# A change to a kernel

A Trainium2 kernel in raw Bass. Each change is traced through the code before it is run; then its result is given, and at the end why.

## The inputs

From the reference program:

~~~python
D_MODEL = 1024
BATCH = 1
SEQ = 512
DEPTH = 2
DEC_BATCH = 8
DEC_SEQ = 4
PAST_LEN = 4096
PAGE_SIZE = 128
MIX_WIDTH = D_MODEL
HEAD_DIM = 64
A_HEADS = 4
A_WIDTH = A_HEADS * HEAD_DIM
A_CHUNK = 128
B_GROUPS = 4
B_WIDTH = MIX_WIDTH // 4
CONV_W = 3
C_HEADS = 8
C_WIDTH = C_HEADS * HEAD_DIM
RET_CHUNK = 128
ROPE_BASE = 10000.0
D_FF = -(-8 * D_MODEL // (3 * 256)) * 256
IN_COLS = 2 * A_WIDTH + 3 * B_WIDTH + 4 * C_WIDTH
EPS = 1e-6
kernel_name = 'hybrid_gmlp_shortconv_retention_step'
_drawn_inputs = setup_inputs
def setup_inputs(seed: int = 0) -> dict:
    key = jax.random.key(seed)
    ks = jax.random.split(key, 24)
    nrm = jax.random.normal
    f32 = jnp.float32
    return {
        'x_prompt': nrm(ks[0], (BATCH, SEQ, D_MODEL), f32),
        'x_sample': nrm(ks[1], (DEC_BATCH, DEC_SEQ, D_MODEL), f32),
        'state_ret': nrm(ks[2], (DEPTH, DEC_BATCH, C_HEADS, HEAD_DIM, HEAD_DIM), f32),
        'state_conv': nrm(ks[3], (DEPTH, DEC_BATCH, CONV_W - 1, B_WIDTH), f32),
        'w_in': nrm(ks[4], (DEPTH, D_MODEL, IN_COLS), f32) * D_MODEL ** -0.5,
        'w_out': nrm(ks[5], (DEPTH, MIX_WIDTH, D_MODEL), f32) * MIX_WIDTH ** -0.5,
        'w_s': nrm(ks[6], (DEPTH, A_HEADS, A_CHUNK, A_CHUNK), f32) * A_CHUNK ** -0.5,
        'b_s': 1.0 + 0.1 * nrm(ks[7], (DEPTH, A_HEADS, A_CHUNK), f32),
        'ln_g': 1.0 + 0.05 * nrm(ks[8], (DEPTH, A_WIDTH), f32),
        'ln_b': 0.02 * nrm(ks[9], (DEPTH, A_WIDTH), f32),
        'conv_w': nrm(ks[10], (DEPTH, CONV_W, B_WIDTH), f32) * CONV_W ** -0.5,
        'g_pre_mix': 1.0 + 0.05 * nrm(ks[11], (DEPTH, D_MODEL), f32),
        'g_post_mix': 1.0 + 0.05 * nrm(ks[12], (DEPTH, D_MODEL), f32),
        'g_pre_ffn': 1.0 + 0.05 * nrm(ks[13], (DEPTH, D_MODEL), f32),
        'g_post_ffn': 1.0 + 0.05 * nrm(ks[14], (DEPTH, D_MODEL), f32),
        'w_gate': nrm(ks[15], (DEPTH, D_MODEL, D_FF), f32) * D_MODEL ** -0.5,
        'w_up': nrm(ks[16], (DEPTH, D_MODEL, D_FF), f32) * D_MODEL ** -0.5,
        'w_down': nrm(ks[17], (DEPTH, D_FF, D_MODEL), f32) * D_FF ** -0.5,
    }
def setup_inputs(seed=0):
    import zlib
    import numpy as np
    out = dict(_drawn_inputs(seed))
    spreads = {}
    factors = {'ln_b': 2.877}
    for name, (base, spread) in spreads.items():
        noise = np.random.default_rng([zlib.crc32(name.encode()), seed]).standard_normal(out[name].shape)
        drawn = base * np.exp(spread * noise) if base else spread * noise
        out[name] = __import__('jax').numpy.asarray(drawn.astype(out[name].dtype))
    for name, factor in factors.items():
        out[name] = (out[name] * factor).astype(out[name].dtype)
    return out
~~~

## The kernel

This version passes the check below. Parts that the changes do not touch are left out, as marked.

~~~python
from contextlib import ExitStack
import numpy as np
import concourse.bass as bass
from concourse import mybir
F32 = mybir.dt.float32
F32R = mybir.dt.float32r
ACT = mybir.ActivationFunctionType
ALU = mybir.AluOpType
P = 128
DEPTH, D, FF = 2, 1024, 2816
SEQ, DB, DS = 512, 8, 4
NS = DB * DS
T = SEQ + NS
H2 = T // 2
CH = 128
NC = SEQ // CH
HEADS, HD, AHEADS = 8, 64, 4
HP = HEADS // 2
AW = BW = 256
INC = 3328
KT = D // P
FT = FF // P
EPS = 1e-6
K01, K23, V01, V23, Q01, Q23, AV, AU, BB, BC, BX, G01, G23 = range(13)
WIN_COLUMNS = [7, 8, 9, 10, 5, 6, 1, 0, 2, 3, 4, 11, 12]
N_WIN = 2 * len(WIN_COLUMNS)
N_WOUT = 8
N_FFN = 4 * (FF // 256)
DOWN = [(pair, sum(ks[:i]), nk)
        for pair, ks in enumerate(3 * [[4, 4, 4, 4, 4, 2]] + [[2, 2, 2, 2, 4, 4, 4, 2]])
        for i, nk in enumerate(ks)]
# ... lines 32 to 34 left out
UNITS = DOWN0 + N_DOWN
RING = 4
# ... lines 37 to 43 stand in the diff
    23: ["attend_s", "norm_o3"], 24: ["norm_o4", "state_s0"], 25: ["state_s1"],
# ... lines 45 to 50 stand in the diff
C_ID, C_BLK, C_CDEC, C_CDECS, C_KDEC, C_KDECS, C_BMASK, C_REP, C_SEL = 0, 128, 256, 260, 264, 272, 280, 288, 320
N_CONST = 576
T_DM, T_DMS, T_COS, T_SIN, T_QD, T_TRIL, T_TRILS = 0, 1024, 1280, 1824, 2368, 3008, 3136
N_TAB = 3168
def tables():
# ... lines 56 to 77 left out
    order = sorted(range(HEADS), key=by_parity)
# ... lines 79 to 83 left out
    half = HD // 2
# ... lines 85 to 100 left out
        self.sem, self.per, self.n = sem, per_layer, 0
    def at(self, layer, n):
        return layer * self.per + n
# ... lines 104 to 109 left out
def build(nc, x_prompt, x_sample, state_ret, state_conv, w_in, w_out, w_s, b_s, ln_g, ln_b, conv_w,
          g_pre_mix, g_post_mix, g_pre_ffn, g_post_ffn, w_gate, w_up, w_down, const, table,
          y_prompt, y_sample, ret_prompt, ret_sample, conv_prompt, conv_sample, chunkv_sample):
    ctx = ExitStack()
    with ctx:
        at = [(nc.sbuf_base + 31) // 32 * 32]
        def sb(name, shape, dt=F32, where=None):
            size = 4 * int(np.prod(shape[1:]))
            if where is None:
                where = at[0]
                at[0] += (size + 31) // 32 * 32
            buf = nc.alloc_sbuf_tensor_at(name, shape, dt, offset=where)
            place[name] = where
            return buf
# ... lines 124 to 133 stand in the diff
        acc = sb("acc", [P, 2, T])
        E = [sb(f"evac{i}", [P, 2, T]) for i in range(2)]
        h_hi = sb("h_hi", [P, KT, T], F32R)
        h_lo = sb("h_lo", [P, KT, T], F32R)
        y = sb("y", [P, KT, T], F32, place["h_hi"])
# ... lines 139 to 142 left out
        f_hi = sb("f_hi", [P, FT, T], F32R)
        f_lo = sb("f_lo", [P, FT, T], F32R)
        ffn_end = at[0]
        at[0] = mix0
# ... lines 147 to 149 left out
        qo = sb("qo", [P, HP, T])
        c_lo = sb("c_lo", [P, HP, T], F32R, place["qo"])
        kT = sb("kT", [P, HP, T])
# ... lines 153 to 158 left out
        sg = sb("sg", [P, HP, T])
# ... lines 160 to 168 left out
        vn = sb("vn", [P, NC + 1, AW])
        ln_row = sb("ln_row", [1, 2, AW], F32, place["vn"])
# ... lines 171 to 178 left out
        ln = sb("ln", [P, 2, AW])
# ... lines 180 to 184 left out
        at[0] = mix0
        xrow = sb("xrow", [P, NC + 1, D])
        ident = cst[:, C_ID:C_ID + P]
        ps = ctx.enter_context(nc.psum_tensor("ps", [P, 8, 512], F32))
        def sem(name):
            return ctx.enter_context(nc.semaphore(name))
        def signal(name, per=0):
            return Signal(sem(name), per)
        w_landed = [sem(f"w_landed{s}") for s in range(RING)]
# ... lines 194 to 205 stand in the diff
        stored = signal("stored", 16 * 12)
        prm_ready = signal("prm_ready", 1)
# ... lines 208 to 219 left out
        r_post_made = signal("r_post_made", 2 * 2)
        x_updated = signal("x_updated", 2 * 8)
        win_done, win_out = signal("win_done", N_WIN // 2), signal("win_out", N_WIN)
# ... lines 223 to 242 left out
        silu_g = signal("silu_g", 2)
        c_made, c_hi_made, c_lo_made = signal("c_made", 2), signal("c_hi_made", 2), signal("c_lo_made", 2)
        y_stored = signal("y_stored")
        vec_own = Own(sem("vec_own"), VEC_OWN)
        block = ctx.enter_context(nc.Block())
        def cols(half):
# ... lines 249 to 254 stand in the diff
            e, h = [((1, 0), (0, 0), (1, 1)), ((0, 1), (1, 0), (0, 0))][half][pair - 1]
            return E[e][:, :, cols(h)]
        def alone(eng):
            eng.sem_inc(waits_carried, 1)
        def pair_done(eng, layer, half, done, n, pos, more=0):
            if half == 0:
                eng.wait_ge(done.sem, done.at(layer, n))
            else:
                eng.wait_ge(w_used[pos % RING], USES[pos % RING] * layer + pos // RING + more + 2)
# ... lines 264 to 266 left out
        def _(sp):
            def load(layer, pos, more, src, nk=4):
                s = pos % RING
                sp.wait_ge(w_used[s], USES[s] * layer + pos // RING + more + 1)
                alone(sp)
                sp.dma_start(w_raw[s][:, 0:nk, :], src).then_inc(w_landed[s], 16)
# ... lines 273 to 278 stand in the diff
                        load(l, 2 * i + kh, 0, part(w_in, l, 4 * kh, 4, 256 * c))
                for n, (c, kh) in enumerate(OUT_ORDER):
                    load(l, OUT0 + n, 0, part(w_out, l, 4 * kh, 4, 256 * c))
                with sp.Fori(0, FT // 2) as j:
                    for i, w in enumerate((w_gate, w_up)):
                        for kh in range(2):
# ... lines 285 to 301 stand in the diff
                alone(pool)
                pool.memset(z_p[:, :, 0:2], 0.0).then_inc(z_zeroed.sem, 1)
                def table_in(dst, src):
                    pool.dma_start(dst, src).then_inc(tables_landed.sem, 16)
# ... lines 306 to 315 left out
                def store(dst, src):
                    pool.dma_start(dst, src).then_inc(stored.sem, 16)
# ... lines 318 to 335 left out
                pool.wait_ge(stored.sem, stored.at(l + 1, 0))
        @block.tensor
        def _(pe):
# ... lines 339 to 341 left out
            def unit_half(layer, pos, more, ks, source, group, half, first, last, done=None,
# ... lines 343 to 361 left out
                elif done is not None:
                    mm.then_inc(done.sem, 1)
# ... lines 364 to 383 left out
            def normed_units(layer, norm, pos, dones, out, sum_last=lambda: None):
                for half in range(2):
                    for i in range(4):
# ... lines 387 to 392 left out
                        kh = i % 2
                        unit_half(layer, pos + i, 0, range(4 * kh, 4 * kh + 4), from_h, i // 2, half, kh == 0, kh == 1,
                                  dones[i // 2] if kh else None, h_ready if i < 2 else (lambda k: None))
# ... lines 396 to 398 left out
                            sum_squares(layer, pre_acc, 6 * norm + 3, pre_sum, 6, 0)
                pe.wait_ge(*out)
# ... lines 401 to 416 stand in the diff
                    ins.then_inc(mix_pe.sem, 1)
                    task[0] += 1
                def after(signal, n):
                    pe.wait_ge(signal.sem, signal.at(l, n))
                def setup_weights():
                    pe.wait_ge(tables_landed.sem, tables_landed.at(l, 16 * 13))
                    pe.wait_ge(win_out.sem, win_out.at(l, 4))
                    pe.matmul(ps[:, 5, 0:512], ones[0:1, :], ln_row[:].rearrange("p a c -> p (a c)"),
                              start=True, stop=True)
                    for h in range(AHEADS):
                        tr = transpose(ps[:, 4, P * h:P * h + P], ws_in[:, h, :], ident)
                    task_done(tr)
                def setup_rows():
                    after(spatial_made, 1)
                    for hp in range(2):
                        pe.matmul(ps[:, 7, CH * hp:CH * hp + CH], cst[0:AHEADS, C_SEL + P * hp:C_SEL + P * hp + P],
                                  bs_row[:], start=True, stop=True)
                        transpose(ps[:, 7, 256 + 2 * DB * hp:256 + 2 * DB * (hp + 1)],
                                  sc_in[:, P * hp:P * hp + P], ident[0:2 * DB, 0:2 * DB])
                    first = ws_t[0:DS, :, 0:DS].rearrange("p h (o t) -> p h o t", o=1)
                    task_done(pe.matmul(ps[0:NS, 6, 0:AHEADS * NS].rearrange("p (h b t) -> p h b t", h=AHEADS, t=DS),
                                        cst[0:DS, C_REP:C_REP + NS], over(first, [DS, AHEADS, DB, DS]),
                                        start=True, stop=True))
                def turn(src, bank, dst_c, rows_bank, free):
# ... lines 441 to 449 left out
                def turn_v(hp):
                    def free():
                        pe.wait_ge(win_out.sem, win_out.at(l, 2 * (V01 + hp // 2) + 2))
# ... lines 453 to 457 left out
                def turn_av():
                    pe.wait_ge(win_out.sem, win_out.at(l, 2 * AV + 2))
                    after(v_tok_made, 5)
                    after(k_tok_made, 5)
                    for c in range(NC):
                        for ct in range(2):
                            tr = transpose(ps[:, 6 + c // 2, 256 * (c % 2) + P * ct:256 * (c % 2) + P * ct + P],
                                           E[AV % 2][:, ct, P * c:P * c + P], ident)
                    task_done(tr)
                def turn_av_s():
                    after(probs_made, 1)
                    for ct in range(2):
                        tr = transpose(ps[0:NS, 4, P * ct:P * ct + P], E[AV % 2][:, ct, SEQ:T], ident)
# ... lines 471 to 515 left out
                def attend_s():
# ... lines 517 to 529 left out
                    for ct in range(2):
                        tr = transpose(ps[0:2 + 2 * DB, 5, P * ct:P * ct + P], z_last[:, ct, :], ident)
# ... lines 532 to 587 left out
                for u in range(N_WIN):
                    pair, kh = u // 2, u % 2
                    def before(half, u=u, pair=pair, kh=kh):
                        if kh == 0:
                            pe.wait_ge(win_out.sem, win_out.at(l, 2 * (pair - 1) + half + 1) if pair > 2
                                       else win_out.at(l, half + 1))
                    if u == 0:
                        normed_units(l, 0, 0, (win_done, win_done), (win_out.sem, win_out.at(l, 1)))
# ... lines 596 to 601 left out
                for n, (pair, kh) in enumerate(OUT_ORDER):
# ... lines 603 to 605 left out
                    if n == 0:
                        pe.wait_ge(win_out.sem, win_out.at(l, N_WIN))
# ... lines 608 to 620 left out
                for half in range(2):
                    pe.wait_ge(post_sq.sem, post_sq.at(l, 6 + half) + 1)
                    for n in (6, 7):
                        kh = n - 6
# ... lines 625 to 627 left out
                def ffn_pair(j):
                    for i, (done, out) in enumerate(((gate_done, gate_out), (up_done, up_out))):
                        for kh in range(2):
# ... lines 631 to 633 left out
                            unit(l, FFN0 + 2 * i + kh, j, range(4 * kh, 4 * kh + 4), from_h, i,
                                 kh == 0, kh == 1, done if kh else None, before)
# ... lines 636 to 656 left out
                for half in range(2):
                    for n in range(N_DOWN - DOWN_TAIL, N_DOWN):
# ... lines 659 to 687 stand in the diff
                def pre_half(norm, gain, half, updated, pos):
                    for pair in range(4):
                        updated(pair)
                        for ct in range(2):
                            k = 2 * pair + ct
                            act.activation(h_hi[:, k, cols(half)], x[:, k, cols(half)], ACT.Copy,
                                           scale=prm[:, gain + k:gain + k + 1]).then_inc(h_hi_made.sem, 1)
# ... lines 695 to 697 left out
                            act.wait_ge(pre_acc.sem, pre_acc.at(l, 6 * norm + pair - 1))
                        act.activation(square_room(half, pair), x[:, 2 * pair:2 * pair + 2, cols(half)],
# ... lines 700 to 705 stand in the diff
                                   bias=eps[:, 0:1], scale=1.0 / D).then_inc(pre_root.sem, 1)
                def post_half(norm, pair, gain, pos, half):
# ... lines 708 to 713 left out
                    squares = acc if pair == 0 else E[0]
                    for ct in range(2):
                        k = 2 * pair + ct
                        act.activation(y[:, k, cols(half)], ps[:, 4 * group + 2 * half + ct, 0:H2], ACT.Copy,
                                       scale=prm[:, gain + k:gain + k + 1]).then_inc(y_made.sem, 1)
                    act.activation(squares[:, :, cols(half)], bank_pair(group, half), ACT.Square)\
                       .then_inc(post_sq.sem, 1)
                def post_root_half(norm, half):
                    act.wait_ge(post_sum.sem, post_sum.at(l, 2 * norm + half + 1))
                    act.activation(r_post[:, 0, cols(half)], ps[:, 2 + half, 0:H2], ACT.Sqrt,
                                   bias=eps[:, 0:1], scale=1.0 / D).then_inc(post_root.sem, 1)
# ... lines 725 to 731 left out
                def swap(pair, n):
                    act.wait_ge(win_out.sem, win_out.at(l, 2 * pair + 2))
# ... lines 734 to 739 left out
                def v_tok_out(hp):
# ... lines 741 to 744 left out
                    if hp == HP - 1:
                        act.activation(v_tok[0:NS, NC, :], ps[0:NS, 7, :], ACT.Copy).then_inc(v_tok_made.sem, 1)
                def o_out(c):
# ... lines 748 to 756 left out
                    act.activation(qo[:, :, CH * c:CH * c + m], o, ACT.Copy).then_inc(o_made.sem, 1)
                def o_root(c):
                    after(mix_pe, TASK[f"norm_o{c}"])
                    n = HP * (CH if c < NC else NS)
                    act.activation(rn[:, c % 2].rearrange("p q i -> p (q i)")[:, 0:n], ps[:, 7, 0:n], ACT.Sqrt,
                                   bias=eps[:, 0:1]).then_inc(o_rooted.sem, 1)
# ... lines 763 to 766 left out
                for u in range(2, N_WIN):
# ... lines 768 to 770 left out
                    pair, kh = u // 2, u % 2
# ... lines 772 to 781 left out
                    if u == 14:
                        ln_root(P, slice(0, NC), 1)
                    if u == 15:
                        ln_root(NS, slice(NC, NC + 1), 2)
# ... lines 786 to 789 left out
                    if u == 20:
                        after(a_made, 2)
                        act.activation(ab_hi[:, 0:2, :], a_u[:], ACT.Copy).then_inc(ab_hi_made.sem, 1)
                    if u == 21:
                        after(z_made, 1)
                        act.activation(z_last[:, :, 0:2], z_p[:, :, SEQ:SEQ + 2], ACT.Copy)
                        for ct in range(2):
                            ins = act.activation(z_last[:, ct, 2:].rearrange("p (b w) -> p b w", w=2),
                                                 z_s[:, ct, :, DS:DS + 2], ACT.Copy)
                        ins.then_inc(z_last_made.sem, 1)
                    if u == 23:
                        o_out(NC)
                        after(b_made, 1)
# ... lines 803 to 812 stand in the diff
                for n in range(N_WOUT):
                    split(l, OUT0 + n + LEAD)
# ... lines 815 to 819 left out
                for half in range(2):
                    if half:
                        post_root_half(0, 1)
                    pre_half(1, G_PRE_FFN, half,
                             lambda pair: act.wait_ge(x_updated.sem, x_updated.at(l, 4 * half + pair + 1)), FFN0)
                def ffn_pair(j, first):
# ... lines 826 to 834 left out
                    for half in range(2):
                        act.wait_ge(gate_out.sem, gate_out.at(l, j * 2 + half + 1 + 2))
                        act.activation(E[1][:, :, cols(half)], E[0][:, :, cols(half)], ACT.Silu)\
# ... lines 838 to 841 left out
                    for half in range(2):
                        act.wait_ge(f_made.sem, f_made.at(l, j * 2 + half + 1))
                        act.activation(f_hi[:, bass.ds(j * 2, 2), cols(half)], acc[:, :, cols(half)], ACT.Copy)\
                           .then_inc(f_hi_made.sem, 1)
                after(stored, stored.per)
# ... lines 847 to 852 stand in the diff
                    if k0 + nk == FT:
                        for half in range(2):
                            post_half(1, pair, G_POST_FFN, DOWN0 + n, half)
# ... lines 856 to 872 stand in the diff
            vec.sem_inc(up_out.sem, 2)
            def split(layer, pos, more=0, nk=4):
                s = pos % RING
# ... lines 876 to 884 stand in the diff
                vec_own.n = 0
                def after(signal, n):
# ... lines 887 to 889 left out
                def low_tiles(norm, gain, half, pair):
                    for k in (2 * pair, 2 * pair + 1):
                        vec.wait_ge(h_hi_made.sem, h_hi_made.at(l, 16 * norm + 8 * half + k + 1))
                        vec.scalar_tensor_tensor(h_lo[:, k, cols(half)], x[:, k, cols(half)],
                                                 prm[:, gain + k:gain + k + 1], h_hi[:, k, cols(half)],
# ... lines 895 to 907 left out
                def scaled_out(dst, group, half, out, done, n, pos, more=0):
                    pair_done(vec, l, half, done, n, pos, more)
                    vec.tensor_tensor(dst[:, :, cols(half)], bank_pair(group, half),
                                      over(r_pre[:, :, cols(half)], [P, 2, H2]), ALU.mult).then_inc(out.sem, 1)
                def post_add(norm, pair, half):
                    n = 6 * norm + 2 * (pair - 1) + half
                    vec.wait_ge(post_sq.sem, post_sq.at(l, 8 * norm + 2 * pair + half + 1) + 4)
                    if pair > 1:
                        vec.wait_ge(post_acc.sem, post_acc.at(l, n - 1))
                    vec.tensor_tensor(acc[:, :, cols(half)], acc[:, :, cols(half)], E[0][:, :, cols(half)],
                                      ALU.add).then_inc(post_acc.sem, 1)
                def recip_post(norm, half):
                    vec.wait_ge(post_root.sem, post_root.at(l, 2 * norm + half + 1))
                    vec.reciprocal(r_post[:, 0, cols(half)], r_post[:, 0, cols(half)]).then_inc(r_post_made.sem, 1)
                    vec.wait_ge(r_post_made.sem, r_post_made.at(l, 2 * norm + half + 1))
                    vec.wait_ge(y_made.sem, y_made.at(l, 16 * norm + 14 + 2 * half))
                def update(half, pair):
                    yy = y[:, 2 * pair:2 * pair + 2, cols(half)]
                    xx = x[:, 2 * pair:2 * pair + 2, cols(half)]
# ... lines 927 to 933 stand in the diff
                for half in range(2):
                    for pair in range(4):
# ... lines 936 to 941 left out
                def rope(pair, n, dst):
                    hp = 2 * (n % 2)
                    cos = over(tab[:, T_COS:T_COS + T].rearrange("p (o t) -> p o t", o=1), [P, 2, T])
                    sin = over(tab[:, T_SIN:T_SIN + T].rearrange("p (o t) -> p o t", o=1), [P, 2, T])
                    out = dst[:, hp:hp + 2, :]
                    vec.tensor_tensor(out, E[pair % 2][:], cos, ALU.mult)
# ... lines 948 to 950 left out
                def k_tok_out(hp):
                    after(mix_pe, TASK[f"turn_k{hp}"])
                    kdec = cst[:, C_KDEC + 2 * hp:C_KDEC + 2 * hp + 2]
# ... lines 954 to 959 left out
                    if hp == HP - 1:
                        vec.tensor_tensor(
                            k_tok[0:NS, NC, :].rearrange("p (h d) -> p h d", h=HEADS),
                            ps[0:NS, 6, :].rearrange("p (h d) -> p h d", h=HEADS),
                            over(cst[0:NS, C_KDECS:C_KDECS + HEADS].rearrange("p (h o) -> p h o", o=1),
# ... lines 965 to 973 left out
                def state_out(c):
# ... lines 975 to 978 left out
                    dec = over(cst[:, C_CDEC:C_CDEC + HP].rearrange("p (q o) -> p q o", o=1), [P, HP, HD])
                    then(vec.tensor_tensor(st_p[:], st_p[:], dec, ALU.mult))
                    vec.tensor_tensor(st_p[:], st_p[:], upd, ALU.add).then_inc(state_made.sem, 1)
                def o_norm(c):
# ... lines 983 to 985 left out
                    after(o_rooted, c + 1)
# ... lines 987 to 993 stand in the diff
                    after(vec_own, n_own)
                    alone(vec)
# ... lines 996 to 1001 stand in the diff
                    for c in chunks:
                        ins = vec.tensor_scalar(vn[0:m, c, :], src(c), mv[0:m, c, 0:1], rstd[0:m, c:c + 1],
                                                ALU.subtract, ALU.mult)
                    ins.then_inc(vn_read.sem, 1)
                    after(vn_read, n)
                    shape = [m, len(chunks), AW]
# ... lines 1008 to 1013 stand in the diff
                        recip_pre(0, 1)
                        scaled_out(E[K01], 0, 1, win_out, win_done, 1, 1)
                    split(l, u + LEAD)
                    if u == 2:
                        recip_pre(0, 0)
                        scaled_out(E[K01], 0, 0, win_out, win_done, 1, 1)
                    if u == 3:
                        for half in range(2):
                            scaled_out(E[K23], 1, half, win_out, win_done, 2, 3)
                        vec.wait_ge(win_out.sem, win_out.at(l, 4))
                        vec.wait_ge(tables_landed.sem, tables_landed.at(l, 16 * 13))
                        rope(K01, 0, kT)
                    elif kh:
# ... lines 1027 to 1036 left out
                        dst = {AU: a_u, BB: b_b}.get(pair, E[pair % 2])
                        for half in range(2):
                            scaled_out(dst, 0, half, win_out, win_done, pair + 1, 2 * pair + 1)
# ... lines 1040 to 1045 stand in the diff
                                               over(tab[:, T_TRIL:T_TRIL + P].rearrange("p (o i) -> p o i", o=1),
                                                    [P, AHEADS, CH]), ALU.mult).then_inc(spatial_made.sem, 1)
                        vec.tensor_copy(ln[:].rearrange("p a c -> p (a c)"), ps[:, 5, :])
                        after(mix_pe, TASK["setup_rows"])
# ... lines 1050 to 1058 left out
                    if kh and pair in (Q01, Q23):
# ... lines 1060 to 1062 left out
                            k_tok_out(hp)
                    if u == 13:
# ... lines 1065 to 1074 stand in the diff
                        q_decay(c + 1)
                        state_out(c)
                    if u in (17, 19, 21, 23):
                        o_norm((u - 17) // 2)
                    if u == 17:
                        after(mix_pe, TASK["mix_tokens"])
                        mixed = ps[:, 4:6, :].rearrange("p h (c i) -> p h c i", c=NC)
                        for hp in range(2):
                            ins = vec.tensor_tensor(E[1][:, hp, 0:SEQ].rearrange("p (c i) -> p c i", c=NC),
# ... lines 1084 to 1086 left out
                        vec.tensor_tensor(a_u[:, :, 0:SEQ], a_u[:, :, 0:SEQ], E[1][:, :, 0:SEQ], ALU.mult).then_inc(a_made.sem, 1)
                    if u == 19:
                        after(mix_pe, TASK["mix_tokens_s"])
                        for hp in range(2):
                            ins = vec.tensor_tensor(E[0][:, hp, 0:NS].rearrange("p (b t) -> p b t", t=DS),
# ... lines 1092 to 1095 left out
                        vec.tensor_tensor(a_u[:, :, SEQ:T], a_u[:, :, SEQ:T], E[0][:, :, 0:NS], ALU.mult).then_inc(a_made.sem, 1)
                    if u == 21:
                        zi = [E[BC % 2], E[BX % 2]]
                        vec.tensor_tensor(z_p[:, :, 2:], zi[0][:, :, 0:SEQ], zi[1][:, :, 0:SEQ], ALU.mult)
# ... lines 1100 to 1122 left out
                        vec.tensor_tensor(qds[:], qo[:, :, SEQ:T], qdec[:, :, CH:CH + NS], ALU.mult).then_inc(q_decayed.sem, 1)
# ... lines 1124 to 1155 left out
                for i in range(2):
                    after(silu_g, i + 1)
                    oo = qo[:, 2 * i:2 * i + 2, :]
                    vec.tensor_tensor(oo, oo, sg[:, 2 * i:2 * i + 2, :], ALU.mult).then_inc(c_made.sem, 1)
# ... lines 1160 to 1183 left out
                def ffn_pair(j, first):
                    if first:
# ... lines 1186 to 1190 left out
                        scaled_out(E[0], 0, 1, gate_out, gate_done, j + 1, FFN0 + 1, j)
                    else:
                        split(l, FFN0 + 2, j)
                        split(l, FFN0 + 3, j)
                        for half in range(2):
                            scaled_out(E[0], 0, half, gate_out, gate_done, j + 1, FFN0 + 1, j)
                        split(l, FFN0 + 4, j)
                        split(l, FFN0 + 5, j)
                    for half in range(2):
# ... lines 1200 to 1202 left out
                        vec.tensor_tensor(acc[:, :, cols(half)], acc[:, :, cols(half)], E[1][:, :, cols(half)],
                                          ALU.mult).then_inc(f_made.sem, 1)
                    for half in range(2):
                        vec.wait_ge(f_hi_made.sem, f_hi_made.at(l, j * 2 + half + 1))
                        vec.tensor_tensor(f_lo[:, bass.ds(j * 2, 2), cols(half)], acc[:, :, cols(half)],
                                          f_hi[:, bass.ds(j * 2, 2), cols(half)], ALU.subtract)\
                           .then_inc(f_lo_made.sem, 1)
                after(stored, stored.per)
# ... lines 1211 to 1213 left out
                for n, (pair, k0, nk) in enumerate(DOWN):
                    if n + LEAD < N_DOWN:
# ... lines 1216 to 1231 stand in the diff
         (DEPTH, 1, 2, BW), (DEPTH, DB, 2, BW), (DEPTH, DB, DS, AHEADS, HD)]
def kernel(**inputs):
# ... lines 1234 to 1237 left out
    named["const"], named["table"] = tables()
# ... lines 1239 to 1242 left out
    for i, shape in enumerate(_OUTS):
# ... lines 1244 to 1247 left out
~~~

## The check

Each version is built for the chip and then run in the instruction-level simulator with its race detector on. The run must end, and the outputs must be finite and agree with the reference within bounds. A version can fail by a data race, a semaphore race, a deadlock, NaN or inf, wrong values, a read of memory that it has not written, or a refusal by the build. The simulator fills memory that was never written with NaN and refuses most reads of bytes that still belong to an earlier tile.

## Change 1, to the kernel above

~~~diff
--- before.py
+++ after.py
@@ -37,7 +37,7 @@
 USES = [sum(1 for u in range(UNITS) if u % RING == s) for s in range(RING)]
 LEAD = 2
 TASKS_AFTER = {
-    3: ["setup_weights"], 4: ["setup_rows"], 5: ["turn_k0"], 6: ["turn_k1"], 7: ["turn_k2", "turn_k3"],
+    4: ["setup_weights"], 5: ["setup_rows"], 6: ["turn_k0", "turn_k1"], 7: ["turn_k2", "turn_k3"],
     8: ["turn_v0", "turn_v1"], 9: ["turn_v2"], 10: ["turn_v3"], 13: ["scores0"], 14: ["turn_av"],
     15: ["turn_av_s"], 16: ["chunk0"], 17: ["mix_tokens", "norm_o0"], 18: ["chunk1"],
     19: ["mix_tokens_s", "norm_o1"], 20: ["chunk2"], 21: ["norm_o2"], 22: ["chunk3"],
@@ -45,6 +45,7 @@
 }
 TASK = {name: n + 1 for n, name in enumerate(t for ts in TASKS_AFTER.values() for t in ts)}
 OUT_ORDER = [(0, 0), (1, 0), (0, 1), (1, 1), (2, 0), (2, 1), (3, 0), (3, 1)]
+BY_SCALAR, BY_VECTOR = [0, 1, 2, 3, 4, 6, 8], [5, 7, 9]
 OUT_LAST = {2: 0, 3: 1, 5: 2, 7: 3}
 G_PRE_MIX, G_POST_MIX, G_PRE_FFN, G_POST_FFN, CONV = 0, 8, 16, 24, 32
 NPRM = 38
@@ -124,10 +125,11 @@
         place = {}
         cst = sb("cst", [P, N_CONST])
         x = sb("x", [P, KT, T])
-        prm_all = sb("prm_all", [P, DEPTH, NPRM])
+        prm_all = sb("prm_all", [P, DEPTH * NPRM])
         prm = sb("prm", [P, NPRM])
         prow = sb("prow", [2 * NPRM, P])
         eps = sb("eps", [P, 1])
+        spare = sb("spare", [P, 1])
         ones = sb("ones", [P, P])
         r_pre = sb("r_pre", [P, 1, T])
         r_post = sb("r_post", [P, 1, T])
@@ -194,12 +196,14 @@
         w_hi_made = [sem(f"w_hi_made{s}") for s in range(RING)]
         w_lo_made = [sem(f"w_lo_made{s}") for s in range(RING)]
         w_used = [sem(f"w_used{s}") for s in range(RING)]
-        x_landed, const_landed = sem("x_landed"), sem("const_landed")
+        x_landed = [sem(f"x_landed{c}") for c in range(NC + 1)]
+        const_landed, prm_landed = sem("const_landed"), sem("prm_landed")
         eps_set = sem("eps_set")
         waits_carried = sem("waits_carried")
         turned_in, turned_in_out = sem("turned_in"), sem("turned_in_out")
+        turned_in_low = sem("turned_in_low")
         prm_turned, x_ready = sem("prm_turned"), sem("x_ready")
-        final_turned, final_out = sem("final_turned"), sem("final_out")
+        final_turned, final_out, final_out_vec = sem("final_turned"), sem("final_out"), sem("final_out_vec")
         mix_free = sem("mix_free")
         tables_landed = signal("tables_landed", 16 * 13)
         z_zeroed = signal("z_zeroed", 1)
@@ -249,6 +253,15 @@
             return slice(H2 * half, H2 * half + H2)
         def bank_pair(group, half):
             return ps[:, 4 * group + 2 * half:4 * group + 2 * half + 2, 0:H2]
+        def load_chunk(eng, c):
+            src = x_prompt[0, P * c:P * c + P, :] if c < NC else x_sample.rearrange("b t d -> (b t) d")
+            eng.dma_start(xrow[0:rows_of(c), c, :], src).then_inc(x_landed[c], 16)
+        def rows_out(eng, n, copy, done):
+            c, kq = n // 2, n % 2
+            eng.wait_ge(final_turned, n + 1)
+            copy(xrow[0:rows_of(c), c, 512 * kq:512 * kq + 512], ps[0:rows_of(c), n % 8, :]).then_inc(done, 1)
+        def rows_of(c):
+            return P if c < NC else NS
         def square_room(half, pair):
             if pair == 0:
                 return acc[:, :, cols(half)]
@@ -273,6 +286,9 @@
             def part(w, layer, k0, nk, c0):
                 rows = w[bass.ds(layer, 1), P * k0:P * (k0 + nk), bass.ds(c0, 256)]
                 return rows.rearrange("o (k p) c -> p (o k) c", p=P)
+            sp.dma_start(cst[:], const).then_inc(const_landed, 16)
+            for c in (1, 3, NC):
+                load_chunk(sp, c)
             with sp.Fori(0, DEPTH) as l:
                 for i, c in enumerate(WIN_COLUMNS):
                     for kh in range(2):
@@ -285,17 +301,18 @@
                             load(l, FFN0 + 2 * i + kh, j, part(w, l, 4 * kh, 4, j * 256))
                 for n, (c, k0, nk) in enumerate(DOWN):
                     load(l, DOWN0 + n, 0, part(w_down, l, k0, nk, 256 * c), nk)
+            for n in range(2 * (NC + 1)):
+                c, kq = n // 2, n % 2
+                order, done = (BY_SCALAR, final_out) if n in BY_SCALAR else (BY_VECTOR, final_out_vec)
+                sp.wait_ge(done, order.index(n) + 1)
+                dst = y_prompt[0, P * c:P * c + P, :] if c < NC else y_sample.rearrange("b t d -> (b t) d")
+                part_ = slice(512 * kq, 512 * kq + 512)
+                sp.dma_start(dst[:, part_], xrow[0:rows_of(c), c, part_]).then_inc(y_stored.sem, 16)
+            sp.wait_ge(y_stored.sem, 16 * 2 * (NC + 1))
         @block.gpsimd
         def _(pool):
             pool.memset(ones[:], 1.0).then_inc(eps_set, 1)
             pool.memset(eps[:], EPS).then_inc(eps_set, 1)
-            pool.dma_start(cst[:], const).then_inc(const_landed, 16)
-            for l in range(DEPTH):
-                for i, g in enumerate((g_pre_mix, g_post_mix, g_pre_ffn, g_post_ffn)):
-                    pool.dma_start(prow[NPRM * l + 8 * i:NPRM * l + 8 * i + 8, :],
-                                   g[l].rearrange("(t p) -> t p", p=P)).then_inc(const_landed, 16)
-                pool.dma_start(prow[NPRM * l + CONV:NPRM * l + CONV + 6, :],
-                               conv_w[l].rearrange("w (t p) -> (w t) p", p=P)).then_inc(const_landed, 16)
             with pool.Fori(0, DEPTH) as l:
                 one = bass.ds(l, 1)
                 pool.wait_ge(mix_free, l + 1)
@@ -401,16 +418,23 @@
                 sum_squares(layer, pre_acc, 6 * norm + 6, pre_sum, 0, 1)
                 pe.wait_ge(pre_root.sem, pre_root.at(layer, 2 * norm + 2))
             pe.wait_ge(eps_set, 2)
-            pe.wait_ge(const_landed, 16 * 11)
-            transpose(ps[:, 0, 0:2 * NPRM], prow[:], ident[0:2 * NPRM, 0:2 * NPRM]).then_inc(prm_turned, 1)
-            pe.wait_ge(x_landed, 32)
-            for k in range(KT):
-                if k >= 2:
-                    pe.wait_ge(turned_in_out, k - 1)
-                for c in range(NC):
-                    transpose(ps[:, 4 + k % 2, P * c:P * c + P], xrow[:, c, P * k:P * k + P], ident)
-                transpose(ps[:, 6 + k % 2, 0:NS], xrow[0:NS, NC, P * k:P * k + P],
-                          ident[0:NS, 0:NS]).then_inc(turned_in, 1)
+            pe.wait_ge(const_landed, 16)
+            for c in range(NC + 1):
+                if c == NC - 1:
+                    pe.wait_ge(prm_turned, 2)
+                if c == NC:
+                    pe.wait_ge(turned_in_out, 1)
+                    pe.wait_ge(turned_in_low, 1)
+                pe.wait_ge(x_landed[c], 16)
+                m = rows_of(c)
+                for k in range(KT):
+                    tr = transpose(ps[:, 2 * (c % NC) + k // 4, m * (k % 4):m * (k % 4) + m],
+                                   xrow[0:m, c, P * k:P * k + P], ident[0:m, 0:m])
+                tr.then_inc(turned_in, 1)
+                if c == 0:
+                    pe.wait_ge(prm_landed, 16 * 5)
+                    transpose(ps[:, 7, 0:DEPTH * NPRM], prow[:],
+                              ident[0:DEPTH * NPRM, 0:DEPTH * NPRM]).then_inc(prm_turned, 1)
             with pe.Fori(0, DEPTH) as l:
                 task = [0]
                 def task_done(ins):
@@ -659,29 +683,39 @@
                         down_half(n, half, (lambda: post_sums(1, 0)) if half and n == N_DOWN - DOWN_TAIL
                                   else (lambda: None))
                 post_sums(1, 1)
-            pe.wait_ge(x_updated.sem, x_updated.at(DEPTH, 0))
-            pe.wait_ge(r_post_made.sem, r_post_made.at(DEPTH, 0))
             for n in range(2 * (NC + 1)):
                 c, kq = n // 2, n % 2
-                m = P if c < NC else NS
+                if n in (0, 4):
+                    pe.wait_ge(x_updated.sem, x_updated.at(DEPTH, 0) - (4 if n == 0 else 0))
+                if n == 2:
+                    pe.wait_ge(r_post_made.sem, r_post_made.at(DEPTH, 0))
                 if n >= 8:
-                    pe.wait_ge(final_out, n - 7)
+                    pe.wait_ge(final_out, 1)
+                m = rows_of(c)
                 for k in range(4):
                     tr = transpose(ps[0:m, n % 8, P * k:P * k + P], x[:, 4 * kq + k, P * c:P * c + m], ident)
                 tr.then_inc(final_turned, 1)
         @block.scalar
         def _(act):
-            act.dma_start(xrow[:, 0:NC, :], x_prompt[0].rearrange("(c p) d -> p c d", p=P)).then_inc(x_landed, 16)
-            act.dma_start(xrow[0:NS, NC, :], x_sample.rearrange("b t d -> (b t) d")).then_inc(x_landed, 16)
+            for c in (0, 2):
+                load_chunk(act, c)
+            for i, g in enumerate((g_pre_mix, g_post_mix, g_pre_ffn, g_post_ffn)):
+                act.dma_start(prow[8 * DEPTH * i:8 * DEPTH * (i + 1), :],
+                              g.rearrange("l (t p) -> (l t) p", p=P)).then_inc(prm_landed, 16)
+            act.dma_start(prow[DEPTH * CONV:, :],
+                          conv_w.rearrange("l w (t p) -> (l w t) p", p=P)).then_inc(prm_landed, 16)
             act.sem_inc(post_sq.sem, 4)
             def split(layer, pos, more=0, nk=4):
                 s = pos % RING
                 act.wait_ge(w_landed[s], (USES[s] * layer + pos // RING + more + 1) * 16)
                 act.activation(w_hi[s][:, 0:nk, :], w_raw[s][:, 0:nk, :], ACT.Copy).then_inc(w_hi_made[s], 1)
-            for k in range(KT):
-                act.wait_ge(turned_in, k + 1)
-                act.activation(x[:, k, 0:SEQ], ps[:, 4 + k % 2, :], ACT.Copy)
-                act.activation(x[:, k, SEQ:T], ps[:, 6 + k % 2, 0:NS], ACT.Copy).then_inc(turned_in_out, 1)
+            for c in range(NC + 1):
+                act.wait_ge(turned_in, c + 1)
+                m = rows_of(c)
+                act.activation(x[:, 0:4, P * c:P * c + m],
+                               ps[:, 2 * (c % NC), 0:4 * m].rearrange("p (k t) -> p k t", k=4), ACT.Copy)\
+                   .then_inc(turned_in_out, 1)
+            act.wait_ge(turned_in_out, NC + 1)
             with act.Fori(0, DEPTH) as l:
                 def after(signal, n):
                     act.wait_ge(signal.sem, signal.at(l, n))
@@ -700,6 +734,8 @@
                                        ACT.Square).then_inc(pre_sq.sem, 1)
                     if half == 0:
                         split(l, pos + 3)
+                def root_table():
+                    act.activation(spare[:], eps[:], ACT.Sqrt)
                 def pre_root_half(norm, half):
                     act.wait_ge(pre_sum.sem, pre_sum.at(l, 2 * norm + half + 1))
                     act.activation(r_pre[:, 0, cols(half)], ps[:, 6 - 6 * half, 0:H2], ACT.Sqrt,
@@ -803,10 +839,11 @@
                         act.activation(ab_hi[:, 2:4, :], b_b[:], ACT.Copy).then_inc(ab_hi_made.sem, 1)
                     if u == 24:
                         o_root(NC)
-                    if kh and pair in (G01, G23):
-                        act.wait_ge(win_out.sem, win_out.at(l, 2 * pair + 2))
-                        act.activation(sg[:, 2 * (pair - G01):2 * (pair - G01) + 2, :],
-                                                       E[pair % 2][:], ACT.Silu).then_inc(silu_g.sem, 1)
+                for pair in (G01, G23):
+                    act.wait_ge(win_out.sem, win_out.at(l, 2 * pair + 2))
+                    act.activation(sg[:, 2 * (pair - G01):2 * (pair - G01) + 2, :], E[pair % 2][:], ACT.Silu)\
+                       .then_inc(silu_g.sem, 1)
+                root_table()
                 for i in range(2):
                     after(c_made, i + 1)
                     act.activation(c_hi[:, 2 * i:2 * i + 2, :], qo[:, 2 * i:2 * i + 2, :], ACT.Copy).then_inc(c_hi_made.sem, 1)
@@ -847,6 +884,7 @@
                 ffn_pair(0, True)
                 with act.Fori(1, FT // 2) as j:
                     ffn_pair(j, False)
+                root_table()
                 for n, (pair, k0, nk) in enumerate(DOWN):
                     if n + LEAD < N_DOWN:
                         split(l, DOWN0 + n + LEAD, nk=DOWN[n + LEAD][2])
@@ -856,17 +894,8 @@
                             if pair == 3:
                                 post_root_half(1, half)
             act.wait_ge(stored.sem, stored.at(DEPTH, 0))
-            for n in range(2 * (NC + 1)):
-                c, kq = n // 2, n % 2
-                m = P if c < NC else NS
-                act.wait_ge(final_turned, n + 1)
-                act.activation(xrow[0:m, c, 512 * kq:512 * kq + 512], ps[0:m, n % 8, :], ACT.Copy)\
-                   .then_inc(final_out, 1)
-                if kq:
-                    act.wait_ge(final_out, n + 1)
-                    dst = y_prompt[0, P * c:P * c + P, :] if c < NC else y_sample.rearrange("b t d -> (b t) d")
-                    act.dma_start(dst, xrow[0:m, c, :]).then_inc(y_stored.sem, 16)
-            act.wait_ge(y_stored.sem, 16 * (NC + 1))
+            for n in BY_SCALAR:
+                rows_out(act, n, lambda dst, src: act.activation(dst, src, ACT.Copy), final_out)
         @block.vector
         def _(vec):
             vec.sem_inc(gate_out.sem, 2)
@@ -876,9 +905,16 @@
                 vec.wait_ge(w_hi_made[s], USES[s] * layer + pos // RING + more + 1)
                 vec.tensor_tensor(w_lo[s][:, 0:nk, :], w_raw[s][:, 0:nk, :], w_hi[s][:, 0:nk, :], ALU.subtract)\
                    .then_inc(w_lo_made[s], 1)
-            vec.wait_ge(prm_turned, 1)
-            vec.tensor_copy(prm_all[:].rearrange("p l n -> p (l n)"), ps[:, 0, 0:2 * NPRM]).then_inc(prm_turned, 1)
-            vec.wait_ge(turned_in_out, KT)
+            for c in range(NC + 1):
+                vec.wait_ge(turned_in, c + 1)
+                m = rows_of(c)
+                vec.tensor_copy(x[:, 4:8, P * c:P * c + m],
+                                ps[:, 2 * (c % NC) + 1, 0:4 * m].rearrange("p (k t) -> p k t", k=4))\
+                   .then_inc(turned_in_low, 1)
+                if c == 0:
+                    vec.wait_ge(prm_turned, 1)
+                    vec.tensor_copy(prm_all[:], ps[:, 7, 0:DEPTH * NPRM]).then_inc(prm_turned, 1)
+            vec.wait_ge(turned_in_low, NC + 1)
             vec.sem_inc(x_ready, 2)
             vec.sem_inc(mix_free, 1)
             with vec.Fori(0, DEPTH) as l:
@@ -927,7 +963,10 @@
                     then(vec.tensor_tensor(yy, yy, over(r_post[:, :, cols(half)], [P, 2, H2]), ALU.mult))
                     vec.tensor_tensor(xx, xx, yy, ALU.add).then_inc(x_updated.sem, 1)
                 vec.wait_ge(prm_turned, 2)
-                vec.tensor_copy(prm[:], prm_all[:, bass.ds(l, 1), :].rearrange("p o n -> p (o n)"))\
+                gains = prm_all[:, 0:DEPTH * CONV].rearrange("p (i l t) -> p i l t", i=4, l=DEPTH)
+                vec.tensor_copy(prm[:, 0:CONV].rearrange("p (i o t) -> p i o t", i=4, o=1), gains[:, :, bass.ds(l, 1), :])
+                taps = prm_all[:, DEPTH * CONV:].rearrange("p (l n) -> p l n", l=DEPTH)
+                vec.tensor_copy(prm[:, CONV:NPRM].rearrange("p (o n) -> p o n", o=1), taps[:, bass.ds(l, 1), :])\
                    .then_inc(prm_ready.sem, 1)
                 split(l, 0)
                 split(l, 1)
@@ -987,7 +1026,7 @@
                     then(vec.reciprocal(r, r))
                     vec.tensor_tensor(oo, oo, r.rearrange("p (q i) -> p q i", q=HP), ALU.mult)\
                        .then_inc(o_normed.sem, 1)
-                def layer_norm(chunks, src, m, n):
+                def norm_stats(chunks, src, m, n):
                     for c in chunks:
                         ins = vec.bn_stats(bn[0:m, c, :], src(c))
                     n_own = vec_own.mark(ins)
@@ -996,6 +1035,7 @@
                     for c in chunks:
                         ins = vec.bn_aggr(mv[0:m, c, :], bn[0:m, c, :])
                     ins.then_inc(ln_stats.sem, 1)
+                def norm_rows(chunks, src, m, n):
                     part = slice(chunks[0], chunks[-1] + 1)
                     after(ln_rooted, n)
                     then(vec.reciprocal(rstd[0:m, part], rstd[0:m, part]))
@@ -1008,6 +1048,8 @@
                     then(vec.tensor_tensor(vn[0:m, part, :], vn[0:m, part, :], over(ln[0:m, 0:1, :], shape), ALU.mult))
                     vec.tensor_tensor(vn[0:m, part, :], vn[0:m, part, :], over(ln[0:m, 1:2, :], shape), ALU.add)\
                        .then_inc(vn_made.sem, 1)
+                prompt_rows = (range(NC), lambda c: ps[:, 6 + c // 2, 256 * (c % 2):256 * (c % 2) + 256], P, 1)
+                sample_rows = (range(NC, NC + 1), lambda c: ps[0:NS, 4, 0:AW], NS, 2)
                 for u in range(2, N_WIN):
                     pair, kh = u // 2, u % 2
                     if u == 3:
@@ -1040,6 +1082,7 @@
                         vec.wait_ge(win_out.sem, win_out.at(l, 2 * pair + 2))
                     if u == 4:
                         rope(K23, 1, kT)
+                    if u == 5:
                         vec.wait_ge(z_zeroed.sem, z_zeroed.at(l, 1))
                         after(mix_pe, TASK["setup_weights"])
                         vec.tensor_tensor(ws_t[:], ps[:, 4, :].rearrange("p (h i) -> p h i", h=AHEADS),
@@ -1065,10 +1108,13 @@
                         probs_out(0)
                     if u == 14:
                         after(mix_pe, TASK["turn_av"])
-                        layer_norm(range(NC), lambda c: ps[:, 6 + c // 2, 256 * (c % 2):256 * (c % 2) + 256], P, 1)
+                        norm_stats(*prompt_rows)
                     if u == 15:
+                        norm_rows(*prompt_rows)
                         after(mix_pe, TASK["turn_av_s"])
-                        layer_norm(range(NC, NC + 1), lambda c: ps[0:NS, 4, 0:AW], NS, 2)
+                        norm_stats(*sample_rows)
+                    if u == 16:
+                        norm_rows(*sample_rows)
                     if u in (16, 18, 20):
                         c = (u - 16) // 2
                         probs_out(c + 1)
@@ -1216,16 +1262,21 @@
                         split(l, DOWN0 + n + LEAD, nk=DOWN[n + LEAD][2])
                     if k0 + nk == FT:
                         for half in range(2):
-                            if pair:
+                            if pair and (pair, half) != (3, 1):
                                 post_add(1, pair, half)
                             if pair == 3:
                                 recip_post(1, half)
                                 for q in range(4):
                                     update(half, q)
+                                    if (half, q) == (0, 1):
+                                        post_add(1, 3, 1)
                                 vec.wait_ge(x_updated.sem, x_updated.at(l, 8 + 4 * half + 4))
                                 vec.sem_inc(x_ready, 1)
                 vec.sem_inc(mix_free, 1)
                 assert vec_own.n == vec_own.per, vec_own.n
+            vec.wait_ge(stored.sem, stored.at(DEPTH, 0))
+            for n in BY_VECTOR:
+                rows_out(vec, n, vec.tensor_copy, final_out_vec)
 _INS = ["x_prompt", "x_sample", "state_ret", "state_conv", "w_in", "w_out", "w_s", "b_s", "ln_g", "ln_b", "conv_w",
         "g_pre_mix", "g_post_mix", "g_pre_ffn", "g_post_ffn", "w_gate", "w_up", "w_down"]
 _OUTS = [(1, SEQ, D), (DB, DS, D), (DEPTH, 1, HEADS, HD, HD), (DEPTH, DB, HEADS, HD, HD),
~~~

### Trace

1. The diff, in order.
 - `TASKS_AFTER`: setup_weights, setup_rows and turn_k0 each move one unit later. The order of names is kept.
 - `BY_SCALAR`/`BY_VECTOR`: split of the ten final copies.
 - `prm_all` flat, new `spare`, new semaphores: per-chunk `x_landed`, `prm_landed`, `turned_in_low`, `final_out_vec`.
 - Helpers `load_chunk`, `rows_out`, `rows_of`.
 - sync: loads const and chunks 1, 3, 4; stores the ten output pieces.
 - gpsimd: const and parameter loads removed.
 - tensor: turn-in by chunk; final transposes with changed waits.
 - scalar: loads chunks 0, 2 and parameters; copies x tiles 0..3; `root_table`; G Silu moved after the loop; final copies for seven n.
 - vector: copies x tiles 4..7; parameter copies; ws_t work at u 5; layer norm split; `post_add(1, 3, 1)` moved; final copies for n 5, 7, 9.

2. Order of tasks. The relative order of names is unchanged, so the TASK numbers stay. The vector engine at u 5 waits for `setup_weights`, which the tensor engine runs after unit 4. It then increments `spatial_made`, which setup_rows awaits after unit 5, and waits for `setup_rows`. The call `split(l, u + LEAD)` for u 3 precedes this block, so tensor unit 5 already has its weights. No cycle appears in the printed lines. The lines around `k_tok_out` are left out.

3. Parameters. Are rows and views matched? `prow[8 * DEPTH * i:...]` takes g as `(l t)`, so the row is 16i + 8l + t, and conv rows start at 64 and number 12, total 76 = DEPTH*NPRM. The view `(i l t)` over 64 columns, then `(l n)` over 12, picks the same places. Five DMAs bring `prm_landed` to 80, which is what `16 * 5` awaits. `prow` is whole before the transpose.

4. Turn-in banks. Chunk c uses banks 2(c%4) and 2(c%4)+1: c 0 has 0 and 1, c 3 has 6 and 7, c 4 has 0 and 1 again. The parameter transpose uses bank 7 after c 0; its reader raises `prm_turned` to 2, and the tensor engine waits for 2 at c 3. At c 4 it waits `turned_in_out` 1 and `turned_in_low` 1, so both c 0 readers are done. Four tiles of 128 columns make 512 fp32, one bank. The scalar engine reads even banks, the vector engine odd ones, so those two copies share no bank. `ident` comes from cst, covered by const_landed 16, now one DMA. Closed by those waits.

5. Who writes x before use? Scalar writes tiles 0..3 and waits `turned_in_out` 5; vector writes 4..7, waits `turned_in_low` 5, then increments x_ready and mix_free. The scalar wait on x_ready is in left-out lines. The transposes that read `xrow` have all finished by the fifth `turned_in`, so mix_free may release its bytes.

6. `root_table` reads eps and writes `spare`, one column, in order on scalar. Nothing else reads `spare`. The Silu move leaves the read of `E[pair % 2]` for G01 and G23, which are pairs 11 and 12: E[1] and E[0], whose last writers are those pairs. Nothing printed overwrites them before the loop ends.

7. Layer norm halves: stats at u 14 and 15, rows at 15 and 16. `ln_root` on scalar runs at u 14 and 15 and waits on stats presumably in left-out lines. Prompt rows read banks 6 and 7 up to u 15. The tensor engine's later writers of those banks are in left-out lines, so nothing is claimed there.

8. Tail of the last layer. `post_add(1, 3, 1)` runs after `update(0, 1)`. The half 1 sum needs it, and the vector engine reaches it before `recip_post(1, 1)`. Its own input post_sq for pair 3 half 1 comes from scalar after `post_root_half(1, 0)`, which needs only half 0 of pair 3's squares. No cycle.

9. Final transposes, early waits. n 0 to 3 read x columns 0..255, inside half 0 (272 columns), and x_updated less 4 means half 0's four updates. n 2 writes bank 2, n 3 bank 3; r_post_made complete means both roots there were read. n 4 waits for all updates, before columns 256 on and banks 4..7. Those hold.

10. Final transposes, reuse of banks. Ten pieces use bank n % 8: n 8 reuses bank 0, n 9 reuses bank 1. The guard was `pe.wait_ge(final_out, n - 7)`, that is 1 and 2. Now it is `pe.wait_ge(final_out, 1)` for both. Is n 1 read out before n 9 writes bank 1? n 0 and n 1 are both in BY_SCALAR, at positions 0 and 1; scalar raises final_out to 1 after n 0 and to 2 after n 1. At n 9 the wait for 1 is met by copy 0 alone.

11. Could another chain order them? Tensor waits between n 1 and n 9 are r_post_made and x_updated, both from vector. Those depend on scalar's `post_root_half(1, 1)`, which scalar issues before `stored` and before `rows_out`. So nothing tensor awaits follows scalar's copy of n 1. Vector copies of 5, 7 and 9 raise `final_out_vec`, which tensor never awaits. The Trainium skill's PSUM page says that engines touching one bank and quadrant must be kept apart by a semaphore; n 9 writes partitions 0..31 of bank 1, and scalar reads partitions 0..127 of it. The pair is left unordered.

12. Remaining places. sync waits per piece on the right order index, 7 on final_out and 3 on final_out_vec, and 160 on y_stored for ten DMAs. For the vector copies, the wait on `final_turned` in `rows_out` covers the xrow overlay. These close.

13. Weighing: the unordered pair in step 11 is independent of schedule as an ordering fact, though in time the copy of n 1 may well come first, leaving values right. A race detector that follows semaphores is expected to report the write of n 9 into bank 1 against the scalar read of n 1. The left-out lines carry the remaining doubt.

Verdict before the run: it fails with a data race (chance of passing: 6 in 100).

### Result

The version failed with a data race.

~~~text
PsumBankConflict: PSUM bank conflict (core 0): PE WRITE(ps) and the earlier Activation READ(ps) both use PSUM bank 1, partitions 0-31, and nothing orders them: the earlier instruction is Activation instruction #616 and engine PE is only synchronized with Activation instructions through #615.
Prior Instruction I-5519 : ACT Activation wait:S[final_turned]>=2 out=[dt.float32@xrow_116_set+512:[[5120, 128], [1, 512]]] in=[dt.float32@ps_set+512:[[4096, 128], [1, 512]], 0, 1, 0] func=ActivationFunctionType.Copy  update:S[final_out]++1
Current Instruction I-4852 :  PE Matmult wait:S[final_out]>=1 out=[dt.float32@ps_set+512:[[4096, 32], [1, 128]]] in=[dt.float32@cst_49_set:[[576, 128], [1, 128]], dt.float32@x_50_set+2688:[[4352, 128], [1, 32]]] start_tensor_calc=True stop_tensor_calc=True is_transpose=True tile_size=(128, 32) tile_position=(0, 0) 
~~~

## Trying a fix

Steps 10 and 11 found this fault. The message's PE write into bank 1, partitions 0-31, is piece 9; the Activation read #616, waiting for `final_turned` 2, is the copy of piece 1. The wait `final_out` >= 1 reaches only #615, the copy of piece 0. A repair must make piece 9 wait for 2, which `n - 7` supplies.

~~~diff
--- before.py
+++ after.py
@@ -691,5 +691,5 @@
                     pe.wait_ge(r_post_made.sem, r_post_made.at(DEPTH, 0))
                 if n >= 8:
-                    pe.wait_ge(final_out, 1)
+                    pe.wait_ge(final_out, n - 7)
                 m = rows_of(c)
                 for k in range(4):
~~~

Piece 8 waits for `final_out` 1 and piece 9 for 2, and `BY_SCALAR` begins 0, 1, so each wait covers the copy out of the bank being rewritten. Both copies need only `final_turned` 1 and 2, raised earlier, so no cycle arises. Pieces 8 and 9 are the only ones that reuse a bank in this loop. The remaining risk is a second fault that the first hid, in the stores or in left-out lines. Chance of passing: 88 in 100.

The patched version passed the check.

The run confirms that the restored count closes the reported conflict; the patched version was not run on a chip. The patch cures the fault. It gives up only the overlap of piece 9's transposes with the copy of piece 1; piece 8 still waits for 1. The forecast's "Both copies need only `final_turned` 1 and 2" is false: the scalar engine also waits for `stored.at(DEPTH, 0)` before either copy.

## Why change 1 failed

Before the change, the growing count `n - 7` made each reuse of a bank wait for that bank's own copy. The rule that decides the case is the check's bank-conflict rule, and the Trainium skill's PSUM page gives the same one: two engines on one bank and quadrant need a semaphore between them. The page says that an overlap raises a hardware error and spoils reads, so a chip could return wrong values if the two met.

The trace in hindsight. The forecast before the first run was right. Step 10 decided it, by setting the constant wait against the positions of 0 and 1 in `BY_SCALAR`, and step 11 looked for another chain and found none; the message confirms both. One sentence of step 11 is false as written: its list of the tensor engine's waits between pieces 1 and 9 leaves out `final_out` >= 1 at piece 8, which scalar raises. That wait covers only the copy of piece 0, so the finding stands. In step 8, "which needs only half 0" rests partly on left-out lines, though the printed loop does put half 1's `post_half` after half 0's root. Steps 2, 5 and 7 also lean on left-out lines; the pass of the patched version shows that their doubts raise no failure in the check.

To carry over. When the wait that guards the reuse of PSUM banks in a loop is changed, check for each reuse that the awaited value can be reached only after that bank's last reader on another engine has finished, or that another chain of waits orders the reuse after that reader.
